# Gated-recurrence, attention and feed-forward backbone with modulated layer normalisation

A Trainium2 kernel in Tile, and a series of changes to it. Each change is traced through the code, then its result is given.

The kernel keeps 640 tokens as five residual tiles `x[t]` of 128 rows in SBUF and passes them through recurrent mixers, an attention mixer and feed-forward blocks. Each fp32 operand of the large products is split into a high and a low float32r part, and `mm3` issues three TensorE matmuls into one PSUM bank. VectorE and ScalarE evacuate the banks, `fold` adds gated results into `x`, and `layer_norm` with `to_hidden` writes the next transposed hidden tile `h`. In the recurrent mixer, `intra` handles products within a tile, `chain` steps the state over 64-token chunks, and `inter` adds the state's contribution to the bank `o`. Pools with a fixed number of slots per tag bound the buffers; tracked reads and writes order the engines, and `tc.issue_after` adds scheduling edges on one engine.

## The inputs

The reference program's inputs, by name, type and shape:

~~~text
x_prompt: float32 [1, 128, 1024]
x_sample: float32 [1, 512, 1024]
state_hgrn: float32 [1, 1, 2, 4, 128, 128]
state_gla: float32 [1, 1, 2, 4, 64, 128]
cache_k: float32 [1, 1, 128, 4, 64]
cache_v: float32 [1, 1, 128, 4, 64]
c: float32 [1, 1024]
c_ctx: float32 [1024]
w_mod: float32 [2, 1024, 9216]
b_mod: float32 [2, 9216]
ln_g: float32 [2, 3, 1024]
ln_b: float32 [2, 3, 1024]
ffn_w1: float32 [2, 2, 1024, 2816]
ffn_w3: float32 [2, 2, 1024, 2816]
ffn_w2: float32 [2, 2, 2816, 1024]
w_in_ab: float32 [1, 1024, 4128]
hgrn_lb: float32 [2, 2, 512]
gla_gate_up: float32 [1, 2, 16, 256]
gla_gate_b: float32 [1, 2, 256]
norm_a: float32 [1, 128]
norm_b: float32 [1, 128]
w_out_ab: float32 [1, 1024, 1024]
w_qkv_c: float32 [1, 1024, 1536]
sink_c: float32 [1, 16]
w_out_c: float32 [1, 1024, 1024]
~~~

## The kernel

This version passes the check below. Parts that the changes do not touch are left out, as marked.

~~~python
import math
from contextlib import ExitStack, nullcontext
import numpy as np
import concourse.bass as bass
import concourse.tile as tile
from concourse import mybir
from concourse._compat import with_exitstack
F32 = mybir.dt.float32
F32R = mybir.dt.float32r
BF16 = mybir.dt.bfloat16
U8 = mybir.dt.uint8
AF = mybir.ActivationFunctionType
ALU = mybir.AluOpType
AX = mybir.AxisListType
P = 128
D = 1024
KT = D // P
NTT = 5
NTOK = NTT * P
FF = 2816
FT = FF // P
ALPHA = 4.0 ** 0.25
LN_EPS = 1e-5
RMS_EPS = 1e-6
DOWN = {1: (0, 1), 3: (2,), 4: (3, 4), 6: (5, 6), 8: (7, 8), 10: (9, 10)}
DOWN_DIRECT = {4: (0, 1, 2, 3), 9: (4, 5, 6, 7, 8), 10: (9, 10)}
PLAIN = 2
HALF = NTOK // 2
NCH = NTOK // 64
@with_exitstack
def tile_backbone(ctx, tc, A):
    nc = tc.nc
    PS = bass.MemoryType.PSUM
    const = ctx.enter_context(tc.tile_pool(name="const", bufs=1))
    xp = ctx.enter_context(tc.tile_pool(name="xp", bufs=1))
    hp = ctx.enter_context(tc.tile_pool(name="hp", bufs=1))
    gp = ctx.enter_context(tc.tile_pool(name="gp", bufs=1))
    lnp = ctx.enter_context(tc.tile_pool(name="lnp", bufs=2))
    rawp = ctx.enter_context(tc.tile_pool(name="rawp", bufs=2))
    wp = ctx.enter_context(tc.tile_pool(name="wp", bufs=4))
    sm = ctx.enter_context(tc.tile_pool(name="sm", bufs=4))
    pst = ctx.enter_context(tc.tile_pool(name="pst", bufs=2, space=PS))
    def cload(name, shape, src, dt=F32):
        t = const.tile(shape, dt, name=name)
        nc.gpsimd.dma_start(t, src)
        return t
    self32 = lnp.tile([4, 2, P], F32, tag="hf", name="self32")
    nc.sync.dma_start(self32, A["sel"])
    ident = cload("ident", [P, P], A["ident"])
    x = [xp.tile([P, D], F32, name=f"x{t}") for t in range(NTT)]
    sel = const.tile([4, 2, P], F32R, name="sel")
    nc.scalar.copy(sel, self32)
    mhalf = const.tile([P, 8], F32, name="mhalf")
# ... lines 54 to 56 left out
    modc = [const.tile([P, 2, 72], F32, name=f"modc{l}") for l in range(2)]
    state = {}
    def after_pow(on=True):
        return tc.issue_after(state["pow"]) if on and "pow" in state else nullcontext()
    def pow_mhalf(dst, src, n):
        state["pow"] = nc.gpsimd.tensor_tensor(dst, src, mhalf[:, 0:n], op=ALU.pow).ins
    def split(raw, dst):
        nc.scalar.copy(dst[:, 0], raw)
        nc.vector.tensor_tensor(dst[:, 1], raw, dst[:, 0].bitcast(F32), op=ALU.subtract)
    def wunit(src, pool=None):
        raw = rawp.tile([P, D], F32, tag="raw", name="raw")
        nc.sync.dma_start(raw, src)
        w = (pool or wp).tile([P, 2, D], F32R, tag="w", name="w")
        split(raw, w)
        return w
    def mm3(out, lhi, llo, rhi, rlo, start, stop, **kw):
        nc.tensor.matmul(out, lhi, rhi, start=start, stop=False, **kw)
        nc.tensor.matmul(out, lhi, rlo, start=False, stop=False, **kw)
        nc.tensor.matmul(out, llo, rhi, start=False, stop=stop, **kw)
    hcur = {}
    def new_h():
        hcur["h"] = hp.tile([P, 2, KT, NTOK], F32R, tag="h", name="h")
    def mod_dot(l, ch, raw, cb, mp, vs=(0, 1)):
        for v in vs:
            j = mp.tile([P, D], BF16, tag="junk", name="junk")
            nc.vector.scalar_tensor_tensor(j, raw, 1.0, cb[v], op0=ALU.mult, op1=ALU.mult,
                                           accum_out=modc[l][:, v, ch:ch + 1])
    def mod_chunk(l, ch, cb, mp):
        raw = lnp.tile([P, D], F32, tag="hf", name="mraw")
        with after_pow():
            nc.sync.dma_start(raw, A["wmod"][l, ch])
        mod_dot(l, ch, raw, cb, mp)
    def mod_part_done(l, part):
        sl = slice(part * 8, part * 8 + 8)
        for v in range(2):
            nc.vector.tensor_tensor(modc[l][:, v, sl], modc[l][:, v, sl], bmod[:, l, sl], op=ALU.add)
    def gate_tile(l, part, half, pool=None):
        g = gp.tile([P, 2, D], F32, tag="gate", name="gate")
        gs = sm.tile([P, 8, 2, 2], F32R, tag="gs", name="gs", bufs=1)
# ... lines 96 to 99 left out
        for q in range(2):
            if pool is None:
                row = lnp.tile([4, 512], F32R, tag="hf", name="grow")
            else:
                row = pool.tile([4, 512], F32R, tag="junk", name="grow")
            pt = pst.tile([4, 512], F32, tag="t", name="gpt")
# ... lines 106 to 109 left out
            for v in range(2):
                ps = pst.tile([P, 512], F32, tag="t", name="gps")
# ... lines 112 to 114 left out
    abc = [const.tile([P, 2, 2, KT], F32, name=f"abc{i}") for i in range(2)]
    def affine_cols(i, l, part_shift, part_scale, ln):
        ab = abc[i]
        for v in range(2):
            s = modc[l][:, v, part_scale * 8:part_scale * 8 + 8]
            sh = modc[l][:, v, part_shift * 8:part_shift * 8 + 8]
            gcol, bcol = lncol[:, 0, ln], lncol[:, 1, ln]
            nc.vector.scalar_tensor_tensor(ab[:, v, 0], s, 1.0, gcol, op0=ALU.add, op1=ALU.mult)
            nc.vector.scalar_tensor_tensor(ab[:, v, 1], s, 1.0, bcol, op0=ALU.add, op1=ALU.mult)
            nc.vector.tensor_tensor(ab[:, v, 1], ab[:, v, 1], sh, op=ALU.add)
        return ab
    def to_hidden(t, src, ab, quarters=(0, 1)):
# ... lines 127 to 129 left out
        hf = lnp.tile([P, KT, P], F32, tag="hf", name="hf")
        for q in quarters:
            ps = pst.tile([P, 4, P], F32, tag="t", name="trps")
# ... lines 133 to 135 left out
            for i in range(4):
                k = q * 4 + i
                nc.scalar.activation(hf[:, k], ps[:, i], AF.Identity,
                                     bias=ab[:, v, 1, k:k + 1], scale=ab[:, v, 0, k:k + 1])
            qs = slice(q * 4, q * 4 + 4)
            hi = h[:, 0, qs, sl]
            if q == 0 and len(quarters) == 2:
                nc.scalar.copy(hi, hf[:, qs])
            else:
                nc.vector.tensor_copy(hi, hf[:, qs])
            nc.vector.tensor_tensor(h[:, 1, qs, sl], hf[:, qs], hi.bitcast(F32), op=ALU.subtract)
    def ln_rows(ln, pool, tag, bufs):
        rows = []
        for i in range(2):
            t = pool.tile([P, D], F32, tag=tag, name="lnbc", bufs=bufs)
# ... lines 151 to 154 left out
    def half_stats(t, dh):
        if t not in stats:
            stats[t] = sm.tile([P, 2, 6], F32, tag=f"bst{t}", name=f"bst{t}", bufs=1)
        nc.vector.bn_stats(stats[t][:, dh], x[t][:, dh * 512:(dh + 1) * 512])
    def layer_norm(t, ab, rows=None, out=None, hidden=True):
        xt = x[t]
        mv = sm.tile([P, 2], F32, tag="mv", name="mv")
        ve = sm.tile([P, 1], F32, tag="ve", name="ve")
        if t in stats:
            nc.vector.bn_aggr(mv, stats.pop(t))
            nc.vector.tensor_scalar(ve, mv[:, 1:2], LN_EPS, None, op0=ALU.add)
        else:
            nm = sm.tile([P, 1], F32, tag="nmr", name="nmr")
            j = rows[2].tile([P, D], BF16, tag="junk", name="junk")
            nc.scalar.activation(j, xt, AF.Copy, accum_out=mv[:, 0:1])
            nc.vector.tensor_scalar(nm, mv[:, 0:1], -1.0 / D, None, op0=ALU.mult)
            nc.vector.tensor_scalar(mv[:, 0:1], mv[:, 0:1], 1.0 / D, None, op0=ALU.mult)
            j = rows[2].tile([P, D], BF16, tag="junk", name="junk")
            nc.scalar.activation(j, xt, AF.Square, bias=nm, accum_out=mv[:, 1:2])
            nc.vector.tensor_scalar(ve, mv[:, 1:2], 1.0 / D, LN_EPS, op0=ALU.mult, op1=ALU.add)
        rs = sm.tile([P, 1], F32, tag="rs", name="rs")
        pow_mhalf(rs, ve, 1)
        if out is None:
            nm = sm.tile([P, 1], F32, tag="nmr", name="nmr")
            nc.vector.tensor_scalar(nm, mv[:, 0:1], rs, -1.0, op0=ALU.mult, op1=ALU.mult)
            for h in range(2):
                sl = slice(h * 512, h * 512 + 512)
                nc.scalar.activation(xt[:, sl], xt[:, sl], AF.Identity, bias=nm, scale=rs)
            if hidden:
                to_hidden(t, xt, ab)
            return
        for h in range(2):
            sl = slice(h * 512, h * 512 + 512)
            nc.vector.scalar_tensor_tensor(xt[:, sl], xt[:, sl], mv[:, 0:1], rows[0][:, sl],
                                           op0=ALU.subtract, op1=ALU.mult)
        for h in range(2):
            sl = slice(h * 512, h * 512 + 512)
            if t < 4:
                nc.scalar.activation(xt[:, sl], xt[:, sl], AF.Copy, scale=rs)
                nc.gpsimd.tensor_tensor(xt[:, sl], xt[:, sl], rows[1][:, sl], op=ALU.add)
            else:
                nc.vector.scalar_tensor_tensor(xt[:, sl], xt[:, sl], rs, rows[1][:, sl], op0=ALU.mult, op1=ALU.add)
            nc.sync.dma_start(out[:, sl], xt[:, sl])
    def ln_affine(ln):
        rows = {}
        def one(i, t):
            if i not in rows:
                rows[i] = lnp.tile([P, D], F32, tag="hf", name="lnbc")
# ... lines 203 to 207 left out
    def fold(t, dh, ps, gate, first, last, eng=None):
        sl = slice(dh * 512, dh * 512 + 512)
        v = 1 if t == 4 else 0
        tmp = sm.tile([P, 512], F32, tag="ftmp", name="ftmp", bufs=2)
        state["dve"] = nc.vector.tensor_tensor(tmp, ps, gate[:, v, sl], op=ALU.mult).ins
        if first:
            nc.vector.scalar_tensor_tensor(x[t][:, sl], x[t][:, sl], ALPHA, tmp, op0=ALU.mult, op1=ALU.add)
        else:
            (eng or nc.vector).tensor_tensor(x[t][:, sl], x[t][:, sl], tmp, op=ALU.add)
        if last:
            half_stats(t, dh)
    def start(cp, gq, psu, raws, product):
        early = {(0, 4): 0, (1, 1): 1, (1, 2): 2}
        crow = lnp.tile([4, D], F32, tag="hf", name="crow")
        nc.sync.dma_start(crow, A["crow"])
        cc = sm.tile([P, KT, 2], F32, tag="cc", name="cc", bufs=1)
        nc.scalar.dma_start(cc, A["ccol"])
        flat = [wp.tile([P, 2, D], F32R, tag="w", name="wst").rearrange("p a b -> p (a b)") for _ in range(4)]
        flat += [gq.tile([P, 2 * 2 * NTOK], F32R, tag="g", name="gst")[:, :2 * D] for _ in range(4)]
        scale, shift = [], []
        for q in range(2):
            for i in range(2):
                f = flat[q * 4 + 2 * i].bitcast(F32).rearrange("p (a b) -> p a b", a=2)
                ch = 8 + q * 4 + 2 * i
                nc.sync.dma_start(f, A["wmod"][0, ch:ch + 2].rearrange("a p d -> p a d"))
                scale += [f[:, 0], f[:, 1]]
                f = flat[q * 4 + 2 * i + 1].bitcast(F32).rearrange("p (a b) -> p a b", a=4)
                nc.sync.dma_start(f, A["wshift"][q, 4 * i:4 * i + 4].rearrange("a p d -> p a d"))
                shift += [f[:, k] for k in range(4)]
            if q == 0:
                for t in range(NTT):
                    nc.sync.dma_start(x[t], A["x"][t * P:(t + 1) * P, :])
            raws(q)
        cb = []
        for v in range(2):
            t = cp.tile([P, D], F32, tag="cb", name="cb", bufs=2)
            for q in range(2):
                ps = psu.tile([P, 512], F32, tag="u", name="cbps")
# ... lines 246 to 251 left out
        for q in range(2):
            ps = psu.tile([P, 512], F32, tag="u", name="mps")
# ... lines 254 to 259 left out
            row = lnp.tile([2, 512], F32, tag="hf", name="mrow")
            nc.scalar.copy(row, ps[0:2])
            pt = pst.tile([P, 4, 2], F32, tag="t", name="mpt")
# ... lines 263 to 276 left out
    lbr = const.tile([P, 2, 2, 4], F32, name="lbr")
    nc.gpsimd.dma_start(lbr, A["hgrn_lb"])
    lb = const.tile([P, 2, 2, 4], F32, name="lb")
    mx = sm.tile([P, 2, 4], F32, tag="lbm", name="lbm")
# ... lines 281 to 288 left out
    def ffn_direct(li, gate_spec, fillers, nxt, ln):
        with ExitStack() as c2:
            rawp2 = c2.enter_context(tc.tile_pool(name="rawp2", bufs=2))
            gq = c2.enter_context(tc.tile_pool(name="gq", bufs=6))
            et = c2.enter_context(tc.tile_pool(name="et", bufs=2))
            cp = c2.enter_context(tc.tile_pool(name="cp", bufs=1))
            psu = c2.enter_context(tc.tile_pool(name="psu", bufs=6, space=PS))
            cb = []
            for v in range(2 if li > 0 else 0):
                t = cp.tile([P, D], F32, tag="cb", name="cb", bufs=2)
# ... lines 299 to 304 left out
            def rawtile(src):
                count["raw"] += 1
                t = (rawp if count["raw"] % 4 in (1, 2) else rawp2).tile([P, D], F32, tag="raw", name="raw")
# ... lines 308 to 312 left out
            def wsplit(raw, home=None):
                if home is None:
                    w = wp.tile([P, 2, D], F32R, tag="w", name="w")
                else:
                    w = home.tile([P, 2, 2, NTOK], F32R, tag="g", name="gw").rearrange("p a b c -> p (a b c)")
# ... lines 318 to 320 left out
            NP = FT // 2
# ... lines 322 to 330 left out
            def up(p, gt):
# ... lines 332 to 337 left out
                def part(g, i, j):
                    w = unit(i, j)
                    for m in range(2):
                        if j == 0:
                            banks[g, i, m] = psu.tile([P, 512], F32, tag="u", name="aps")
                        for k in range(4):
                            o = m * 512 + k * P
                            r = h[:, :, 4 * j + k, g * HALF:(g + 1) * HALF]
                            mm3(banks[g, i, m][:, :HALF], w[:, 0, o:o + P], w[:, 1, o:o + P], r[:, 0], r[:, 1],
                                j + k == 0, j == 1 and k == 3)
# ... lines 348 to 366 left out
                for n, (g, i) in enumerate(order):
                    for j in range(1 if n < early else 0, 2):
                        part(g, i, j)
                    v = et.tile([P, HALF], F32, tag="s", name="s")
# ... lines 371 to 383 left out
            def down(pairs, gs):
                n = len(pairs)
                for dh in range(2):
                    banks = [psu.tile([P, 512], F32, tag="u", name="bps") for _ in range(NTT)]
# ... lines 388 to 396 left out
            def down_last(pairs, gs):
# ... lines 398 to 404 left out
                for t in range(NTT):
                    for dh in range(2):
                        bank = psu.tile([P, 512], F32, tag="u", name="bps")
# ... lines 408 to 414 left out
            def product(n):
                if n == 0:
                    gts[0] = gq.tile([P, 2, 2, NTOK], F32R, tag="g", name="g")
# ... lines 418 to 421 left out
            for p in range(NP):
                if p not in gts:
                    gts[p] = gq.tile([P, 2, 2, NTOK], F32R, tag="g", name="g")
# ... lines 425 to 435 left out
    def ffn_last(li, gate_spec, ln, outs):
        with ExitStack() as c2:
            rawp2 = c2.enter_context(tc.tile_pool(name="rawp2", bufs=2))
            tq = c2.enter_context(tc.tile_pool(name="tq", bufs=1))
            gq = c2.enter_context(tc.tile_pool(name="gq", bufs=2))
            et = c2.enter_context(tc.tile_pool(name="et", bufs=1))
            cp = c2.enter_context(tc.tile_pool(name="cp", bufs=1))
            psu = c2.enter_context(tc.tile_pool(name="psu", bufs=6, space=PS))
            count = {"raw": 0}
            def rawtile(src):
                count["raw"] += 1
                t = (rawp if count["raw"] % 4 in (1, 2) else rawp2).tile([P, D], F32, tag="raw", name="raw")
# ... lines 448 to 450 left out
            tt = tq.tile([P, 6 * 4 * HALF], F32R, tag="t", name="tt").rearrange("p (j a k n) -> p j a k n", j=3, a=2, k=4)
            R = {"B11": h[:, :, 0:4, 0:HALF], "B21": h[:, :, 4:8, 0:HALF], "B22": h[:, :, 4:8, HALF:],
                 "T1": h[:, :, 0:4, HALF:], "T2": tt[:, 0], "T3": tt[:, 1], "T4": tt[:, 2]}
            def wsplit(raw):
                w = wp.tile([P, 2, D], F32R, tag="w", name="w")
                split(raw, w)
                return w
            def temp(tag="m"):
                return et.tile([P, HALF], F32, tag=tag, name=tag, bufs=4 if tag == "m" else 2)
# ... lines 460 to 487 left out
            def plain(p, gt, extra):
# ... lines 489 to 493 left out
                def part(g, i, j):
                    w = ws[i, j]
                    for m in range(2):
                        if j == 0:
                            banks[g, i, m] = psu.tile([P, 512], F32, tag="u", name="aps")
                        for k in range(4):
                            o = m * 512 + k * P
                            r = h[:, :, 4 * j + k, g * HALF:(g + 1) * HALF]
                            mm3(banks[g, i, m][:, :HALF], w[:, 0, o:o + P], w[:, 1, o:o + P], r[:, 0], r[:, 1],
                                j + k == 0, j == 1 and k == 3)
# ... lines 504 to 514 left out
            def pair(p, gt, lead):
# ... lines 516 to 518 left out
                X, Y, Z = {}, {}, {}
                def comb(dst, a, b, op):
                    (nc.vector if lead else nc.gpsimd).tensor_tensor(dst, a, b, op=op)
                def prods(banks, w, name, start):
                    for m in range(2):
                        if start:
                            banks[m] = psu.tile([P, 512], F32, tag="u", name="aps")
                        r = R[name]
                        for k in range(4):
                            o = m * 512 + k * P
                            mm3(banks[m][:, :HALF], w[:, 0, o:o + P], w[:, 1, o:o + P], r[:, 0, k], r[:, 1, k],
                                start and k == 0, k == 3, skip_group_check=True)
                def add(dst, a, b, op=ALU.add):
                    nc.vector.tensor_tensor(dst, a, b, op=op)
                def hidden(a, b, i, j):
# ... lines 534 to 591 left out
            NP = FT // 2
            def down(pairs, gs):
# ... lines 594 to 600 left out
                def part(t, dh, s):
                    if s == 0:
                        banks[t, dh] = psu.tile([P, 512], F32, tag="u", name="bps")
                    w, g = us[dh][s], gs[s]
                    for i in range(2):
                        o = i * 512
                        mm3(banks[t, dh], g[:, 0, i, t * P:(t + 1) * P], g[:, 1, i, t * P:(t + 1) * P],
                            w[:, 0, o:o + 512], w[:, 1, o:o + 512], s + i == 0, s == n - 1 and i == 1)
                if last:
                    order = [(t, dh) for t in range(NTT) for dh in range(2)]
                else:
                    order = [(t, dh) for dh in range(2) for t in range(NTT)]
                early = 0 if n == 1 else 2 if last else 4
                for t, dh in order[:early]:
                    part(t, dh, 0)
                for i, (t, dh) in enumerate(order):
                    for s in range(1 if i < early else 0, n):
                        part(t, dh, s)
                    pool = dh == 0 if last else n > 1 or i % 2 == 0
                    fold(t, dh, banks[t, dh], gates[0], pairs[0] == 0, last and t == 4, nc.gpsimd if pool else None)
                    if last and dh == 1:
                        layer_norm(t, None, rows, outs[t])
            gts = {}
            gates = []
            for p in range(NP):
                gts[p] = gt = gq.tile([P, 2, 2, NTOK], F32R, tag="g", name="g")
# ... lines 627 to 638 left out
    def mods(l, parts):
        fl = []
        for p in parts:
            for ch in range(8):
                def f(cb, cp, l=l, p=p, ch=ch):
                    mod_chunk(l, p * 8 + ch, cb, cp)
                    if ch == 7:
                        mod_part_done(l, p)
                fl.append(f)
        return fl
    def out_proj(src, blocks, gate, first, psp, tag, last=False, ab=None, home=None, ready=()):
        us = {kt: wunit(src[kt]) for kt in ready}
        order = [(t, dh) for t in range(NTT) for dh in range(2)]
        nopen = 2 if ready else 0
        banks = {}
        def part(t, dh, kts, ots, start, stop):
            if start:
                banks[t, dh] = psp.tile([P, 512], F32, tag=tag, name="ops")
            sl = slice(t * P, (t + 1) * P)
            for i, kt in enumerate(kts):
                hi, lo = ots[kt]
                mm3(banks[t, dh], hi[:, sl], lo[:, sl], us[kt][:, 0, dh * 512:dh * 512 + 512],
                    us[kt][:, 1, dh * 512:dh * 512 + 512], start and i == 0, stop and i == len(kts) - 1)
        for t, dh in order[:nopen]:
            part(t, dh, list(ready), ready, True, False)
        yield
        if last:
            ab = ab()
            new_h()
        ots = blocks()
        for kt in ots:
            if kt not in us:
                us[kt] = wunit(src[kt], home() if home else None)
        for i, (t, dh) in enumerate(order):
            part(t, dh, [kt for kt in ots if i >= nopen or kt not in ready], ots, i >= nopen, True)
            fold(t, dh, banks[t, dh], gate, first, last)
            if last and dh == 1:
                layer_norm(t, ab)
    def proj_fm(w, psp, tag, evac, groups=(0, 1)):
        h = hcur["h"]
        for g in groups:
            sl = slice(g * HALF, (g + 1) * HALF)
            ps = psp.tile([P, 512], F32, tag=tag, name="pps")
            for k in range(KT):
                mm3(ps[:, :HALF], w[:, 0, k * P:(k + 1) * P], w[:, 1, k * P:(k + 1) * P],
                    h[:, 0, k, sl], h[:, 1, k, sl], k == 0, k == KT - 1)
            evac(ps[:, :HALF], g * HALF, HALF)
    def proj_tm(ws, psp, tag, evac, tiles=range(NTT)):
        h = hcur["h"]
        for t in tiles:
            ps = psp.tile([P, 512], F32, tag=tag, name="pps")
            for k in range(KT):
                w = ws[k // 4]
                o = (k % 4) * 256
                mm3(ps[:, :256], h[:, 0, k, t * P:(t + 1) * P], h[:, 1, k, t * P:(t + 1) * P],
                    w[:, 0, o:o + 256], w[:, 1, o:o + 256], k == 0, k == KT - 1)
            evac(ps[:, :256], t)
    def mixer_ab(nxt, ln):
        with ExitStack() as c2:
            c1 = c2.enter_context(tc.tile_pool(name="mc1", bufs=1))
            tp = c2.enter_context(tc.tile_pool(name="mtp", bufs=1))
            vsp = c2.enter_context(tc.tile_pool(name="vsp", bufs=1))
            c3 = c2.enter_context(ExitStack())
            ep = c3.enter_context(tc.tile_pool(name="mep", bufs=1))
            psp = c2.enter_context(tc.tile_pool(name="psp", bufs=2, space=PS))
            psc = c2.enter_context(tc.tile_pool(name="psc", bufs=2, space=PS))
            pso = c2.enter_context(tc.tile_pool(name="pso", bufs=2, space=PS))
            masks, ats = [], []
            rsm = c1.tile([P, NTOK + 64], BF16, name="rsm")
            nrm = c1.tile([P, 2], F32, name="nrm")
            gub = c1.tile([P, 2, 2], F32, name="gub")
# ... lines 710 to 712 left out
            def setup_tiles():
                nc.gpsimd.memset(rsm, 1.0)
                nc.gpsimd.memset(rsm.rearrange("p (c t) -> p c t", t=64)[:, :, 0:1], 0.0)
                for d in range(2):
                    m = c1.tile([P, 512], U8, name=f"mk{d}")
                    mf = lnp.tile([P, 512], F32, tag="hf", name="mf")
# ... lines 719 to 721 left out
                for d in range(2):
                    a = c1.tile([P, 512], F32, name=f"ats{d}")
# ... lines 724 to 727 left out
            def scan_unit(q, k, la, d, scale):
# ... lines 729 to 736 left out
                qd = tp.tile([P, NTOK], F32, tag="qd", name="qd", bufs=4)
                nc.scalar.activation(qd, la, AF.Exp, scale=scale)
                nc.vector.tensor_tensor(qd, qd, q, op=ALU.mult)
                ki = ep.tile([P, NTOK], F32, tag="ki", name="ki", bufs=2)
                nc.scalar.activation(ki, la, AF.Exp, scale=-scale)
                nc.vector.tensor_tensor(ki, ki, k, op=ALU.mult)
                eb = tp.tile([P, NCH], F32, tag="eb", name="eb", bufs=4)
                nc.scalar.activation(eb, bv[:, :, last], AF.Exp, scale=scale)
                ku = ep.tile([P, NTOK], F32, tag="ku", name="ku", bufs=1)
# ... lines 746 to 749 left out
                kt = ep.tile([P, NTT, P], F32, tag="kt", name="kt", bufs=3)
                for q4, n in ((0, 4), (4, 1)):
                    ps = pst.tile([P, 4, P], F32, tag="t", name="kps")
# ... lines 753 to 755 left out
                    nc.scalar.copy(kt[:, q4:q4 + n], ps[:, :n])
                return qd, ki, kt, eb
            def intra(units, r0, rn, v, h, t0, n):
                banks = [psc.tile([P, 4, P], F32, tag="c", name="atps") for _ in range(2)]
                ins = None
                for d in (1, 0):
                    qd, ki = units[d][0], units[d][1]
                    with tc.issue_after(ins) if ins else nullcontext():
                        for i in range(n):
                            sl = slice((t0 + i) * P, (t0 + i + 1) * P)
                            last = nc.tensor.matmul(banks[d][:, i], ki[r0:r0 + rn, sl], qd[r0:r0 + rn, sl],
                                                    start=i == 0, stop=i == n - 1, skip_group_check=True).ins
                    ins = last
                for d in (1, 0):
                    nc.vector.copy_predicated(ats[d][:, :n * P], masks[d][:, :n * P],
                                              banks[d][:, :n].rearrange("p a b -> p (a b)"))
                att = tp.tile([P, 4, P], F32, tag="att", name="att", bufs=2)
                nc.vector.tensor_tensor(att[:, :n].rearrange("p a b -> p (a b)"),
                                        ats[0][:, :n * P], ats[1][:, :n * P], op=ALU.add)
                o = pso.tile([P, 4, P], F32, tag="o", name="o")
                def put():
                    for i in range(n):
                        nc.tensor.matmul(o[:, i], att[:, i], v[:, t0 + i, h * P:(h + 1) * P], start=i == 0,
                                         stop=False, skip_group_check=True)
                return o, put
            def chain(order, d, S, heads, unit, done):
                _, _, kt, eb = unit
                upd_chunks = order if done is not None else order[:-1]
                upd, states = {}, {}
                banks = [psc.tile([P, 4, P], F32, tag="c", name="ups") for _ in range(2)]
                ins = None
                for par in (1, 0):
                    cs = [c for c in upd_chunks if c % 2 == par]
                    ps = banks[par]
                    rows = slice(par * 64, par * 64 + 64)
                    with tc.issue_after(ins) if ins else nullcontext():
                        for i, c in enumerate(cs):
                            for (r0, rn, h, v) in heads:
                                last = nc.tensor.matmul(ps[r0:r0 + rn, i], kt[rows, c // 2, r0:r0 + rn],
                                                        v[rows, c // 2, h * P:(h + 1) * P],
                                                        start=i == 0, stop=i == len(cs) - 1,
                                                        skip_group_check=True).ins
                            upd[c] = ps[:, i]
                    ins = last if cs else ins
                state["ups"] = ins
                for c in order:
                    states[c] = S
                    if c in upd:
                        Sn = tp.tile([P, P], F32, tag="S", name="Sn", bufs=11)
                        if S is None:
                            nc.vector.tensor_copy(Sn, upd[c])
                        else:
                            nc.vector.scalar_tensor_tensor(Sn, S, eb[:, c:c + 1], upd[c], op0=ALU.mult, op1=ALU.add)
                        S = Sn
                if done is not None:
                    done(d, S)
                return states
            def inter(order, states, heads, unit, outs, t0):
                for c in order[::-1]:
                    if states[c] is None:
                        continue
                    for (r0, rn, h, v), o in zip(heads, outs):
                        p0 = (c % 2) * 64
                        nc.tensor.matmul(o[p0:p0 + 64, c // 2 - t0], unit[0][r0:r0 + rn, c * 64:c * 64 + 64],
                                         states[c][r0:r0 + rn], start=False, stop=False, skip_group_check=True)
            def finish(o, t0, n, h, sg, w, hi, lo):
                sq = tp.tile([P, 4, P], F32, tag="att", name="sq", bufs=2)
                nc.scalar.activation(sq[:, :n], o[:, :n], AF.Square)
                ss = sm.tile([P, 4], F32, tag="ss", name="ss")
                nc.vector.tensor_reduce(ss[:, :n], sq[:, :n], op=ALU.add, axis=AX.X)
                nc.vector.tensor_scalar(ss[:, :n], ss[:, :n], 1.0 / P, RMS_EPS, op0=ALU.mult, op1=ALU.add)
                rs = sm.tile([P, 4], F32, tag="rs4", name="rs4")
                pow_mhalf(rs[:, :n], ss[:, :n], n)
                on = tp.tile([P, 4, P], F32, tag="att", name="on", bufs=2)
                nc.vector.tensor_tensor(on[:, :n], o[:, :n], rs[:, :n].unsqueeze(2).to_broadcast([P, n, P]),
                                        op=ALU.mult)
                nc.vector.tensor_tensor(on[:, :n], on[:, :n], sg[:, t0:t0 + n, h * P:(h + 1) * P], op=ALU.mult)
                tps = pst.tile([P, 4, P], F32, tag="t", name="otps")
                for i in range(n):
                    nc.tensor.transpose(tps[:, i], on[:, i], ident)
                sl = slice(t0 * P, (t0 + n) * P)
                src = tps[:, :n].rearrange("p a b -> p (a b)")
                nc.scalar.activation(hi[:, sl], src, AF.Copy, scale=w)
                nc.vector.scalar_tensor_tensor(lo[:, sl], src, w, hi[:, sl].bitcast(F32), op0=ALU.mult,
                                               op1=ALU.subtract)
# ... lines 841 to 849 left out
            def silu(dst, ps):
                nc.scalar.activation(dst, ps, AF.Abs)
                nc.scalar.activation(dst, dst, AF.Exp, scale=-1.0)
                nc.scalar.activation(dst, dst, AF.Ln, bias=1.0)
                nc.vector.scalar_tensor_tensor(dst, ps, 0.0, dst, op0=ALU.min, op1=ALU.subtract)
                nc.scalar.activation(dst, dst, AF.Exp)
                return nc.vector.tensor_tensor(dst, dst, ps, op=ALU.mult).ins
            def V(pi):
                v = vsl[pi] = vsp.tile([P, NTT, 256], F32, tag="vv", name="v", bufs=3)
                ws = [wunit(A["win_tm"][pi * 4 + i]) for i in range(2)]
                def value_evac(ps, t):
                    if pi >= 2:
                        nc.scalar.copy(v[:, t], ps)
                        return
                    with tc.issue_after(silu(v[:, t], ps)):
                        if pi == 1:
                            aff[5 + t]()
                proj_tm(ws, psp, "p", value_evac)
            def SG(pi):
                sg = sgl[pi] = vsp.tile([P, NTT, 256], F32, tag="vv", name="sg", bufs=3)
                ws = [wunit(A["win_tm"][pi * 4 + 2 + i]) for i in range(2)]
                def gate_evac(ps, t):
                    with tc.issue_after(silu(sg[:, t], ps)):
                        if pi == 0:
                            aff[t]()
                proj_tm(ws, psp, "p", gate_evac)
            def PA(h):
                s0 = tp.tile([P, 2, P], F32, tag="s0", name="s0", bufs=2)
                nc.gpsimd.dma_start(s0, A["state_hgrn"][:, h].rearrange("s p e -> p s e"))
                st0[h] = s0
                ks, las, fs, mns, todo = [], [], [], [], []
                for d in range(2):
                    w = wunit(A["win_fm"][h * 3 + d])
                    f = tp.tile([P, NTOK], F32, tag="f", name="f", bufs=2)
                    mn = ep.tile([P, NTOK], F32, tag="ku" if d == 0 else "q", name="mn", bufs=1)
                    def ev(ps, o, n, f=f, mn=mn):
                        nc.scalar.activation(f[:, o:o + n], ps, AF.Abs)
                        nc.vector.tensor_scalar(mn[:, o:o + n], ps, 0.0, None, op0=ALU.min)
                    if h == 0:
                        proj_fm(w, psp, "p", ev, (0,))
                        todo.append((w, ev))
                    else:
                        proj_fm(w, psp, "p", ev)
                    fs.append(f)
                    mns.append(mn)
                for w, ev in todo:
                    proj_fm(w, psp, "p", ev, (1,))
                if h == 0:
                    setup()
                for d in range(2):
                    f = fs[d]
                    nc.scalar.activation(f, f, AF.Exp, scale=-1.0)
                    nc.scalar.activation(f, f, AF.Ln, bias=1.0)
                    nc.vector.tensor_tensor(f, mns[d], f, op=ALU.subtract)
                    nc.scalar.activation(f, f, AF.Exp)
                    nc.vector.tensor_scalar(f, f, lb[:, 1, d, h:h + 1], lb[:, 0, d, h:h + 1],
                                            op0=ALU.mult, op1=ALU.add)
                    k = tp.tile([P, NTOK], F32, tag="k", name="k", bufs=2)
                    nc.scalar.activation(k, f, AF.Identity, scale=-1.0, bias=1.0)
                    ks.append(k)
                    las.append(f)
                w = wunit(A["win_fm"][h * 3 + 2])
                q = ep.tile([P, NTOK], F32, tag="q", name="q", bufs=1)
                proj_fm(w, psp, "p", lambda ps, o, n: nc.scalar.copy(q[:, o:o + n], ps))
                for d in range(2):
                    nc.scalar.activation(las[d], las[d], AF.Ln)
                un[h] = [scan_unit(q, ks[d], las[d], d, 1.0) for d in range(2)]
            def PB(pj):
                s0 = tp.tile([P, 2, P], F32, tag="s0", name="s0", bufs=2)
# ... lines 919 to 922 left out
                gup = ep.tile([P, 2, P], F32, tag="gup", name="gup", bufs=1)
                nc.gpsimd.dma_start(gup, A["gate_up"][:, :, pj * P:(pj + 1) * P].rearrange("s p n -> p s n"))
                if pj == 0:
                    w = wunit(A["win_fm"][16])
                    keep["bz"] = lnp.tile([P, NTOK], F32, tag="hf", name="bz")
                    proj_fm(w, psp, "p", lambda ps, o, n: nc.scalar.copy(keep["bz"][:, o:o + n], ps))
                las, mns = [], []
                for d in range(2):
                    la = tp.tile([P, NTOK], F32, tag="f", name="la", bufs=2)
                    mn = ep.tile([P, NTOK], F32, tag="ku" if d == 0 else "q", name="mn", bufs=1)
                    for g in range(2):
                        sl = slice(g * HALF, (g + 1) * HALF)
                        ps = psp.tile([P, 512], F32, tag="p", name="lps")
# ... lines 936 to 948 left out
                k = tp.tile([P, NTOK], F32, tag="k", name="k", bufs=2)
                proj_fm(w, psp, "p", lambda ps, o, n: nc.scalar.copy(k[:, o:o + n], ps))
                w = wunit(A["win_fm"][12 + pj * 2])
                q = ep.tile([P, NTOK], F32, tag="q", name="q", bufs=1)
                proj_fm(w, psp, "p", lambda ps, o, n: nc.scalar.activation(q[:, o:o + n], ps, AF.Copy, scale=0.125))
                un[4 + pj] = [scan_unit(q, k, las[d], d, 1.0 / 16.0) for d in range(2)]
            def heads_of(u):
                if u < 4:
                    return [(0, P, u % 2, vsl[u // 2])]
                return [(0, 64, 0, vsl[u - 2]), (64, 64, 1, vsl[u - 2])]
# ... lines 959 to 966 left out
            def C(u, sample):
                t0, n, order = (0, 4, samp) if sample else (4, 1, prom)
                heads = heads_of(u)
                outs = [intra(un[u], r0, rn, v, h, t0, n) for (r0, rn, h, v) in heads]
                states = [chain(order[d], d, st0[u][:, d] if sample else None, heads, un[u][d],
                                None if sample else saver(u)) for d in range(2)]
                with tc.issue_after(state["ups"]):
                    for _, put in outs:
                        put()
                outs = [o for o, _ in outs]
                with tc.issue_after(state["ups"]):
                    inter(order[0], states[0], heads, un[u][0], outs, t0)
                inter(order[1], states[1], heads, un[u][1], outs, t0)
                opened[u, sample] = outs
            def F(u, sample):
                pi = u // 2 if u < 4 else u - 2
                t0, n = (0, 4) if sample else (4, 1)
                if pi not in ots:
                    ots[pi] = {}
                    tags = ("f", "k", "f", "k") if pi == 3 else ("ot",) * 4
                    for h in range(2):
                        ots[pi][2 * pi + h] = [tp.tile([P, NTOK], F32R, tag=tags[2 * h + i], name="ot",
                                                       bufs=2 if pi == 3 else 4) for i in range(2)]
                for (r0, rn, h, v), o in zip(heads_of(u), opened.pop((u, sample))):
                    finish(o, t0, n, h, sgl[pi], nrm[:, pi // 2:pi // 2 + 1], *ots[pi][2 * pi + h])
            def DD(pi):
                for _ in out_proj(A["wout_ab"], lambda: ots[pi], keep["gate"], pi == 0, psp, "p"):
                    pass
            def CF(u, sample):
                C(u, sample)
                F(u, sample)
# ... lines 998 to 1000 left out
            SG(0)
            C(0, True)
# ... lines 1003 to 1030 left out
            last = out_proj(A["wout_ab"], lambda: {**ots[2], **ots[3]}, keep["gate"], False, psp, "p", True,
                            lambda: affine_cols(*nxt), lambda: keep["home"], ots[2])
            next(last)
            F(5, True)
            CF(5, False)
            c3.close()
            keep["home"] = c3.enter_context(tc.tile_pool(name="wlast", bufs=2))
            for _ in last:
                pass
    def mixer_c(nxt, ln):
        with ExitStack() as c2:
            c1 = c2.enter_context(tc.tile_pool(name="cc1", bufs=1))
            tp = c2.enter_context(tc.tile_pool(name="ctp", bufs=1))
            psu = c2.enter_context(tc.tile_pool(name="psu", bufs=6, space=PS))
            tab = c1.tile([P, 2, 4, 64], F32, name="tab")
            nc.gpsimd.dma_start(tab, A["rope"])
            mkl = tp.tile([P, 2, P], F32, tag="qst", name="mkl", bufs=1)
            nc.gpsimd.dma_start(mkl, A["mask_c"])
            mk = c1.tile([P, 2, P], BF16, name="mk")
            nc.vector.tensor_copy(mk, mkl)
            idb = c1.tile([P, P], BF16, name="idb")
            nc.vector.tensor_copy(idb, ident)
            idr = c1.tile([P, P], F32R, name="idr")
            nc.vector.tensor_copy(idr, ident)
            snk = c1.tile([P, 2, 16], F32, name="snk")
            nc.gpsimd.dma_start(snk[:, 0], A["sink"].unsqueeze(0).to_broadcast([P, 16]))
            nc.vector.tensor_scalar(snk[:, 1], snk[:, 0], -1.0, None, op0=ALU.mult)
            kS = c1.tile([P, 4, 2, 6, P], F32R, name="kS")
            vt = c1.tile([P, 6, 256], F32, name="vt")
            POS = {0: 0, 1: 1, 2: 2, "c": 3, 3: 4, "p": 5}
            def rope(dst, ps, t):
                cos = tab[:, 0, t:t + 1].to_broadcast([P, 4, 64])
                nc.vector.tensor_tensor(dst, ps, cos, op=ALU.mult)
                tmp = tp.tile([P, 4, 64], F32, tag="rt", name="rt", bufs=2)
# ... lines 1065 to 1071 left out
            def keys(kr, pos):
                ks = tp.tile([P, 4, 2, P], F32R, tag="pr", name="kst", bufs=2)
# ... lines 1074 to 1077 left out
                for q in range(2):
                    ps = pst.tile([P, 4, P], F32R, tag="t", name="ktp")
# ... lines 1080 to 1083 left out
            kc = tp.tile([P, 4, 64], F32, tag="kr", name="kc", bufs=2)
# ... lines 1085 to 1088 left out
            def k_evac(ps, t):
                kr = tp.tile([P, 4, 64], F32, tag="kr", name="kr", bufs=2)
# ... lines 1091 to 1111 left out
            def stage_a(u):
# ... lines 1113 to 1116 left out
                ps = psu.tile([P, 512], F32, tag="u", name="qps")
# ... lines 1118 to 1123 left out
                qr = tp.tile([P, 4, 64], F32, tag="qr", name="qr", bufs=1)
# ... lines 1125 to 1128 left out
                qs = tp.tile([P, 4, P], F32R, tag="qst", name="qst", bufs=1)
# ... lines 1130 to 1132 left out
            def stage_a2(u):
                qs = qsts.pop(u)
                tps = pst.tile([P, 4, P], F32R, tag="t", name="qtp")
                for i in range(4):
                    nc.tensor.transpose(tps[:, i], qs[:, i], idr)
                qSs[u] = tp.tile([P, 4, P], F32R, tag="qS", name="qS", bufs=3)
                nc.scalar.copy(qSs[u], tps)
            def stage_b(u, e):
                j, t = divmod(u, NTT)
                blks = blocks[t]
                W = len(blks) * P
# ... lines 1144 to 1150 left out
                pr = tp.tile([P, 2, 512], F32, tag="pr", name="pr", bufs=2)
                prs[u, e] = pr
                mx = sm.tile([P, 2], F32, tag="mx", name="mx")
                banks = []
                for i in range(2):
                    ps = psu.tile([P, 512], F32, tag="u", name="sps")
# ... lines 1157 to 1172 left out
                nm = sm.tile([P, 2], F32, tag="nm", name="nm")
                nc.vector.scalar_tensor_tensor(nm, mx, -0.125, nsk, op0=ALU.mult, op1=ALU.min)
                es = sm.tile([P, 2], F32, tag="es", name="es")
                nc.vector.tensor_tensor(es, psk, nm, op=ALU.add)
                nc.scalar.activation(es, es, AF.Exp)
                rsum = sm.tile([P, 2], F32, tag="rsum", name="rsum")
# ... lines 1179 to 1185 left out
            def stage_c(u, e):
                nb = len(blocks[u % NTT])
                pr = prs.pop((u, e))
                pT = tp.tile([P, 4, 2, P], F32, tag="pT", name="pT", bufs=3)
                for i in range(2):
                    tps = psu.tile([P, 4, P], F32, tag="u", name="ptp")
# ... lines 1192 to 1195 left out
            def stage_c2(u):
# ... lines 1197 to 1200 left out
                po = psu.tile([P, 512], F32, tag="u", name="po")
# ... lines 1202 to 1207 left out
                ot = tp.tile([P, 2, 2, P], F32R, tag="ot", name="ot", bufs=2)
# ... lines 1209 to 1211 left out
            def stage_d(u):
# ... lines 1213 to 1219 left out
                for dh in range(2):
                    ps = psu.tile([P, 512], F32, tag="u", name="ops")
# ... lines 1222 to 1227 left out
            NU = 4 * NTT
# ... lines 1229 to 1256 left out
_OUTS = [("y_prompt", (128, 1024)), ("y_sample", (512, 1024)), ("new_hgrn", (2, 4, 128, 128)),
         ("new_gla", (2, 4, 64, 128)), ("new_k", (128, 4, 64)), ("new_v", (128, 4, 64))]
def _layout(i):
# ... lines 1260 to 1321 left out
    a["mask_fb"] = f(np.stack([np.tile(same & (m <= l), (1, 4)), np.tile(same & (m >= l), (1, 4))]))
# ... lines 1323 to 1333 left out
def kernel(**inputs):
# ... lines 1335 to 1338 left out
    A = {}
    for name, arr in _layout({k: np.asarray(v) for k, v in inputs.items()}).items():
        arrays[f"in_{name}"] = arr
        A[name] = nc.dram_tensor(f"in_{name}", arr.shape, mybir.dt.from_np(arr.dtype), kind="ExternalInput").ap()
    for name, shape in _OUTS:
        A[name] = nc.dram_tensor(f"out_{name}", shape, F32, kind="ExternalOutput").ap()
# ... lines 1345 to 1352 left out
~~~

## The check

Each version is built for the chip and then run in the instruction-level simulator with its race detector on. The run must end, and the outputs must be finite and agree with the reference within bounds. A version can fail by a data race (a PSUM bank conflict among them), a semaphore race, a deadlock, NaN or inf, wrong values, a read of memory that it has not written, or a refusal by the build. The simulator fills memory that was never written with NaN and refuses most reads of bytes that still belong to an earlier tile. Tile gives a tile its slot at its first write; tiles of one tag take their slots in the order in which the code first writes them, while other ready work may be reordered; a deadlock over slots is found when the kernel is built.

## Change 1, to the kernel above

~~~diff
--- before.py
+++ after.py
@@ -990,8 +990,7 @@
                 for (r0, rn, h, v), o in zip(heads_of(u), opened.pop((u, sample))):
                     finish(o, t0, n, h, sgl[pi], nrm[:, pi // 2:pi // 2 + 1], *ots[pi][2 * pi + h])
             def DD(pi):
-                for _ in out_proj(A["wout_ab"], lambda: ots[pi], keep["gate"], pi == 0, psp, "p"):
-                    pass
+                out_proj(A["wout_ab"], ots[pi], keep["gate"], pi == 0, psp, "p")
             def CF(u, sample):
                 C(u, sample)
                 F(u, sample)
~~~

The change makes `DD` call `out_proj` once as a plain statement, passing `ots[pi]` itself where it looped over the call and passed a lambda. Two things are to be checked: whether the body of `out_proj`, with its matmuls and `fold` calls into `x`, is executed by that bare call, and whether the value passed as `blocks` has the type that `out_proj` uses it as.

The body of `out_proj` contains a bare `yield` after its opening loop, so the function is a generator. Calling it builds a generator object and executes none of its lines until something iterates over that object. `DD` now calls it as a statement and drops the object: no `wunit` loads `src[kt]`, no `mm3` writes a `psp` bank, and no `fold` touches `x`.

The second argument is used as `ots = blocks()`, and `DD` now passes `ots[pi]`, the dictionary that `F` fills. Calling a dictionary would raise an error in Python, so this is a second fault. It lies behind the `yield` in a body that is never entered, so the build goes through without meeting it.

The other printed call passes `{**ots[2], **ots[3]}` with `first` as `False`. The blocks of pairs 0 and 1 reach `x` only through `DD`, as does this mixer's `ALPHA` scaling, applied where `pi == 0`. Both are missing. `x` stays finite, and every later layer computes from a wrong residual.

Verdict: it gives wrong values.

Result: the version gave wrong values.

~~~text
output 0 (1, 128, 1024): relative error 5.837e-01 (under 2e-2 is asked for); farthest at (0, 41, 880): -3.2538788318634033 for 2.490795612335205
output 1 (1, 512, 1024): relative error 7.253e-01 (under 2e-2 is asked for); farthest at (0, 170, 694): 2.4529504776000977 for -4.077465534210205
output 2 (1, 1, 2, 4, 128, 128): relative error 2.791e-06 (under 2e-2 is asked for); farthest at (0, 0, 1, 3, 17, 14): 1.9191770553588867 for 1.9191945791244507
output 3 (1, 1, 2, 4, 64, 128): relative error 2.057e-06 (under 2e-2 is asked for); farthest at (0, 0, 1, 3, 63, 127): 44.369422912597656 for 44.36956787109375
output 4 (1, 1, 128, 4, 64): relative error 5.329e-01 (under 2e-2 is asked for); farthest at (0, 0, 4, 3, 10): 3.1511359214782715 for 0.21547691524028778
[cut]
~~~

## Change 2, to the kernel above

~~~diff
--- before.py
+++ after.py
@@ -756,48 +756,37 @@
                     nc.scalar.copy(kt[:, q4:q4 + n], ps[:, :n])
                 return qd, ki, kt, eb
             def intra(units, r0, rn, v, h, t0, n):
-                banks = [psc.tile([P, 4, P], F32, tag="c", name="atps") for _ in range(2)]
-                ins = None
-                for d in (1, 0):
+                for d in range(2):
                     qd, ki = units[d][0], units[d][1]
-                    with tc.issue_after(ins) if ins else nullcontext():
-                        for i in range(n):
-                            sl = slice((t0 + i) * P, (t0 + i + 1) * P)
-                            last = nc.tensor.matmul(banks[d][:, i], ki[r0:r0 + rn, sl], qd[r0:r0 + rn, sl],
-                                                    start=i == 0, stop=i == n - 1, skip_group_check=True).ins
-                    ins = last
-                for d in (1, 0):
+                    ps = psc.tile([P, 4, P], F32, tag="c", name="atps")
+                    for i in range(n):
+                        sl = slice((t0 + i) * P, (t0 + i + 1) * P)
+                        nc.tensor.matmul(ps[:, i], ki[r0:r0 + rn, sl], qd[r0:r0 + rn, sl], start=i == 0,
+                                         stop=i == n - 1, skip_group_check=True)
                     nc.vector.copy_predicated(ats[d][:, :n * P], masks[d][:, :n * P],
-                                              banks[d][:, :n].rearrange("p a b -> p (a b)"))
+                                              ps[:, :n].rearrange("p a b -> p (a b)"))
                 att = tp.tile([P, 4, P], F32, tag="att", name="att", bufs=2)
                 nc.vector.tensor_tensor(att[:, :n].rearrange("p a b -> p (a b)"),
                                         ats[0][:, :n * P], ats[1][:, :n * P], op=ALU.add)
                 o = pso.tile([P, 4, P], F32, tag="o", name="o")
-                def put():
-                    for i in range(n):
-                        nc.tensor.matmul(o[:, i], att[:, i], v[:, t0 + i, h * P:(h + 1) * P], start=i == 0,
-                                         stop=False, skip_group_check=True)
-                return o, put
+                for i in range(n):
+                    nc.tensor.matmul(o[:, i], att[:, i], v[:, t0 + i, h * P:(h + 1) * P], start=i == 0, stop=False,
+                                     skip_group_check=True)
+                return o
             def chain(order, d, S, heads, unit, done):
                 _, _, kt, eb = unit
                 upd_chunks = order if done is not None else order[:-1]
                 upd, states = {}, {}
-                banks = [psc.tile([P, 4, P], F32, tag="c", name="ups") for _ in range(2)]
-                ins = None
-                for par in (1, 0):
+                for par in range(2):
                     cs = [c for c in upd_chunks if c % 2 == par]
-                    ps = banks[par]
+                    ps = psc.tile([P, 4, P], F32, tag="c", name="ups")
                     rows = slice(par * 64, par * 64 + 64)
-                    with tc.issue_after(ins) if ins else nullcontext():
-                        for i, c in enumerate(cs):
-                            for (r0, rn, h, v) in heads:
-                                last = nc.tensor.matmul(ps[r0:r0 + rn, i], kt[rows, c // 2, r0:r0 + rn],
-                                                        v[rows, c // 2, h * P:(h + 1) * P],
-                                                        start=i == 0, stop=i == len(cs) - 1,
-                                                        skip_group_check=True).ins
-                            upd[c] = ps[:, i]
-                    ins = last if cs else ins
-                state["ups"] = ins
+                    for i, c in enumerate(cs):
+                        for (r0, rn, h, v) in heads:
+                            nc.tensor.matmul(ps[r0:r0 + rn, i], kt[rows, c // 2, r0:r0 + rn],
+                                             v[rows, c // 2, h * P:(h + 1) * P],
+                                             start=i == 0, stop=i == len(cs) - 1, skip_group_check=True)
+                        upd[c] = ps[:, i]
                 for c in order:
                     states[c] = S
                     if c in upd:
@@ -869,9 +858,9 @@
                 sg = sgl[pi] = vsp.tile([P, NTT, 256], F32, tag="vv", name="sg", bufs=3)
                 ws = [wunit(A["win_tm"][pi * 4 + 2 + i]) for i in range(2)]
                 def gate_evac(ps, t):
-                    with tc.issue_after(silu(sg[:, t], ps)):
-                        if pi == 0:
-                            aff[t]()
+                    silu(sg[:, t], ps)
+                    if pi == 0:
+                        aff[t]()
                 proj_tm(ws, psp, "p", gate_evac)
             def PA(h):
                 s0 = tp.tile([P, 2, P], F32, tag="s0", name="s0", bufs=2)
@@ -970,13 +959,8 @@
                 outs = [intra(un[u], r0, rn, v, h, t0, n) for (r0, rn, h, v) in heads]
                 states = [chain(order[d], d, st0[u][:, d] if sample else None, heads, un[u][d],
                                 None if sample else saver(u)) for d in range(2)]
-                with tc.issue_after(state["ups"]):
-                    for _, put in outs:
-                        put()
-                outs = [o for o, _ in outs]
-                with tc.issue_after(state["ups"]):
-                    inter(order[0], states[0], heads, un[u][0], outs, t0)
-                inter(order[1], states[1], heads, un[u][1], outs, t0)
+                for d in range(2):
+                    inter(order[d], states[d], heads, un[u][d], outs, t0)
                 opened[u, sample] = outs
             def F(u, sample):
                 pi = u // 2 if u < 4 else u - 2
~~~

The change allocates the `psc` banks of `intra` and `chain` one per pass, inlines `put`, and drops several `tc.issue_after` edges. Two things are to be checked: whether every `atps` and `ups` tile of tag `c` gets one of the two `psc` slots without a circular wait, and whether each `o` bank receives its `start` matmuls from `intra` before `inter` accumulates into it.

In `intra` each `atps` tile is filled by `n` matmuls and read once, by the `copy_predicated` that follows; its other operands hold no `psc` slot. `chain` fills two `ups` banks before any reader, exactly the two slots. Their readers are the `Sn` updates. A sample has eight chunks, so `order[:-1]` gives seven updates per direction against eleven `S` slots. The seven of `d` = 0 free both banks, and the matmuls of `d` = 1 refill them. Four updates take the remaining `S` slots. The fifth waits for `inter` on `order[0]`, ready TensorE work that reads `unit[0]`, the states of `d` = 0 and no `psc` bank. No circle closes.

Each `o` is four columns of 128 fp32, one bank. The matmul with `i` = 0 sets `start`, which by the Trainium skill's PSUM page clears the written-bits of the whole bank, so `i` = 1 to 3 overwrite. `inter` is traced after every `intra` of its `C` and writes the same bytes with `start=False`, so tracked dependencies keep it behind and it accumulates.

Verdict: it passes the check.

Result: the version passed the check.

## Change 3, on top of change 2

~~~diff
--- before.py
+++ after.py
@@ -72,7 +72,7 @@
     def mm3(out, lhi, llo, rhi, rlo, start, stop, **kw):
         nc.tensor.matmul(out, lhi, rhi, start=start, stop=False, **kw)
         nc.tensor.matmul(out, lhi, rlo, start=False, stop=False, **kw)
-        nc.tensor.matmul(out, llo, rhi, start=False, stop=stop, **kw)
+        state["mm"] = nc.tensor.matmul(out, llo, rhi, start=False, stop=stop, **kw).ins
     hcur = {}
     def new_h():
         hcur["h"] = hp.tile([P, 2, KT, NTOK], F32R, tag="h", name="h")
@@ -139,7 +139,7 @@
                                      bias=ab[:, v, 1, k:k + 1], scale=ab[:, v, 0, k:k + 1])
             qs = slice(q * 4, q * 4 + 4)
             hi = h[:, 0, qs, sl]
-            if q == 0 and len(quarters) == 2:
+            if q == 0 and (len(quarters) == 2 or t >= 3):
                 nc.scalar.copy(hi, hf[:, qs])
             else:
                 nc.vector.tensor_copy(hi, hf[:, qs])
@@ -189,11 +189,12 @@
                                            op0=ALU.subtract, op1=ALU.mult)
         for h in range(2):
             sl = slice(h * 512, h * 512 + 512)
-            if t < 4:
+            if t < 3:
                 nc.scalar.activation(xt[:, sl], xt[:, sl], AF.Copy, scale=rs)
                 nc.gpsimd.tensor_tensor(xt[:, sl], xt[:, sl], rows[1][:, sl], op=ALU.add)
             else:
-                nc.vector.scalar_tensor_tensor(xt[:, sl], xt[:, sl], rs, rows[1][:, sl], op0=ALU.mult, op1=ALU.add)
+                state["norm"] = nc.vector.scalar_tensor_tensor(xt[:, sl], xt[:, sl], rs, rows[1][:, sl], op0=ALU.mult,
+                                                               op1=ALU.add).ins
             nc.sync.dma_start(out[:, sl], xt[:, sl])
     def ln_affine(ln):
         rows = {}
@@ -226,14 +227,17 @@
         flat += [gq.tile([P, 2 * 2 * NTOK], F32R, tag="g", name="gst")[:, :2 * D] for _ in range(4)]
         scale, shift = [], []
         for q in range(2):
-            for i in range(2):
-                f = flat[q * 4 + 2 * i].bitcast(F32).rearrange("p (a b) -> p a b", a=2)
-                ch = 8 + q * 4 + 2 * i
-                nc.sync.dma_start(f, A["wmod"][0, ch:ch + 2].rearrange("a p d -> p a d"))
-                scale += [f[:, 0], f[:, 1]]
-                f = flat[q * 4 + 2 * i + 1].bitcast(F32).rearrange("p (a b) -> p a b", a=4)
-                nc.sync.dma_start(f, A["wshift"][q, 4 * i:4 * i + 4].rearrange("a p d -> p a d"))
-                shift += [f[:, k] for k in range(4)]
+            for n, i in (("scale", 0), ("shift", 0), ("shift", 1), ("scale", 1)):
+                f = flat[q * 4 + 2 * i + (n == "shift")].bitcast(F32)
+                if n == "scale":
+                    f = f.rearrange("p (a b) -> p a b", a=2)
+                    ch = 8 + q * 4 + 2 * i
+                    nc.sync.dma_start(f, A["wmod"][0, ch:ch + 2].rearrange("a p d -> p a d"))
+                    scale += [f[:, 0], f[:, 1]]
+                else:
+                    f = f.rearrange("p (a b) -> p a b", a=4)
+                    nc.sync.dma_start(f, A["wshift"][q, 4 * i:4 * i + 4].rearrange("a p d -> p a d"))
+                    shift += [f[:, k] for k in range(4)]
             if q == 0:
                 for t in range(NTT):
                     nc.sync.dma_start(x[t], A["x"][t * P:(t + 1) * P, :])
@@ -610,14 +614,17 @@
                     order = [(t, dh) for t in range(NTT) for dh in range(2)]
                 else:
                     order = [(t, dh) for dh in range(2) for t in range(NTT)]
-                early = 0 if n == 1 else 2 if last else 4
+                early = 0 if n == 1 else 3 if last else 4
                 for t, dh in order[:early]:
                     part(t, dh, 0)
                 for i, (t, dh) in enumerate(order):
                     for s in range(1 if i < early else 0, n):
-                        part(t, dh, s)
-                    pool = dh == 0 if last else n > 1 or i % 2 == 0
-                    fold(t, dh, banks[t, dh], gates[0], pairs[0] == 0, last and t == 4, nc.gpsimd if pool else None)
+                        with tc.issue_after(state["mm"]) if last else nullcontext():
+                            part(t, dh, s)
+                    pool = dh == 0 and t < 4 if last else n > 1 or i % 2 == 0
+                    with tc.issue_after(state["norm"]) if "norm" in state and dh == 1 else nullcontext():
+                        fold(t, dh, banks[t, dh], gates[0], pairs[0] == 0, last and t >= 3,
+                             nc.gpsimd if pool else None)
                     if last and dh == 1:
                         layer_norm(t, None, rows, outs[t])
             gts = {}
@@ -858,9 +865,9 @@
                 sg = sgl[pi] = vsp.tile([P, NTT, 256], F32, tag="vv", name="sg", bufs=3)
                 ws = [wunit(A["win_tm"][pi * 4 + 2 + i]) for i in range(2)]
                 def gate_evac(ps, t):
-                    silu(sg[:, t], ps)
-                    if pi == 0:
-                        aff[t]()
+                    with tc.issue_after(silu(sg[:, t], ps)):
+                        if pi == 0:
+                            aff[t]()
                 proj_tm(ws, psp, "p", gate_evac)
             def PA(h):
                 s0 = tp.tile([P, 2, P], F32, tag="s0", name="s0", bufs=2)
~~~

The change reorders loads in `start`, moves some `to_hidden`, `fold` and `layer_norm` work between engines, and adds ordering edges and a third early bank in `down`. Two things are to be checked: whether the edges from `state["mm"]` and `state["norm"]` leave every `psu` and `ftmp` tile a slot without a circular wait, and whether `stats[3]` covers both final halves of `x[3]` before `bn_aggr`.

The last `down` walks ten banks tile by tile and opens three early. `state["mm"]` is the matmul traced just before, so its edges only hold TensorE to code order. With six `psu` slots, bank k+6 needs bank k, freed by the `tmp` multiply of its `fold`, whose matmuls come earlier in that order. Each of the two `ftmp` slots is freed by the `x[t]` add of its own fold. `state["norm"]` is first set by `layer_norm` of tile 3, so only fold (4, 1) gets that edge. The norm needs folds (3, 0) and (3, 1), while bank (4, 1) is the tenth and last, so no circle forms.

For `t` = 3, `last and t >= 3` is true at both values of `dh`, so `half_stats` covers columns 0 to 511 and 512 to 1023, each after its add. At `dh` = 0 the add runs on GpSimd, and the tracked read of `x[3]` makes `bn_stats` wait. `layer_norm` follows `dh` = 1 and pops a full tile.

The loop in `start` keeps the same `flat` indices and the same list order. The edge in `gate_evac` is the one that the kernel above has.

Verdict: it passes the check.

Result: the version passed the check.

## Change 4, on top of change 2

~~~diff
--- before.py
+++ after.py
@@ -847,20 +847,20 @@
                 v = vsl[pi] = vsp.tile([P, NTT, 256], F32, tag="vv", name="v", bufs=3)
                 ws = [wunit(A["win_tm"][pi * 4 + i]) for i in range(2)]
                 def value_evac(ps, t):
-                    if pi >= 2:
+                    if pi < 2:
+                        silu(v[:, t], ps)
+                    else:
                         nc.scalar.copy(v[:, t], ps)
-                        return
-                    with tc.issue_after(silu(v[:, t], ps)):
-                        if pi == 1:
-                            aff[5 + t]()
+                    if pi == 1:
+                        aff[5 + t]()
                 proj_tm(ws, psp, "p", value_evac)
             def SG(pi):
                 sg = sgl[pi] = vsp.tile([P, NTT, 256], F32, tag="vv", name="sg", bufs=3)
                 ws = [wunit(A["win_tm"][pi * 4 + 2 + i]) for i in range(2)]
                 def gate_evac(ps, t):
-                    silu(sg[:, t], ps)
-                    if pi == 0:
-                        aff[t]()
+                    with tc.issue_after(silu(sg[:, t], ps)):
+                        if pi == 0:
+                            aff[t]()
                 proj_tm(ws, psp, "p", gate_evac)
             def PA(h):
                 s0 = tp.tile([P, 2, P], F32, tag="s0", name="s0", bufs=2)
~~~

The change takes `aff[5 + t]()` out of `tc.issue_after` in `value_evac` and puts `aff[t]()` under it in `gate_evac`. Two things are to be checked: whether data dependencies and `lnp` slots alone keep the `aff[5 + t]()` work correctly ordered, and whether `silu` hands `gate_evac` an instruction behind which `aff[t]()` can be queued without a circular wait.

`tc.issue_after` adds a build-time edge between instructions of one engine; it carries no tracked access. In `value_evac` at `pi == 1` the calls stay `silu(v[:, t], ps)` and then `aff[5 + t]()`, for `t` = 0 to 4 from `proj_tm`. Every tile access is therefore traced in the order of the version it starts from and gets the same read and write dependencies. `ln_affine` takes its rows from `lnp`, tag `hf`, with two slots, and first writes of a tag follow code order, which has not moved. Only a scheduling preference is lost.

`silu` ends in `return nc.vector.tensor_tensor(dst, dst, ps, op=ALU.mult).ins`, so `gate_evac` passes a VectorE instruction that is already traced. That multiply names only `dst` and `ps`. `sg` is the second `vv` tile, following the one of `V(0)`, and the tag has three slots, so its slot is free. `ps` is one of two `psp` banks, filled from `h` and the weights, and `silu` itself frees it. The multiply never waits on `aff[t]`, so the edge points one way and no circle closes.

Verdict: it passes the check.

Result: the version passed the check.

## Change 5, on top of change 4

~~~diff
--- before.py
+++ after.py
@@ -72,7 +72,7 @@
     def mm3(out, lhi, llo, rhi, rlo, start, stop, **kw):
         nc.tensor.matmul(out, lhi, rhi, start=start, stop=False, **kw)
         nc.tensor.matmul(out, lhi, rlo, start=False, stop=False, **kw)
-        nc.tensor.matmul(out, llo, rhi, start=False, stop=stop, **kw)
+        state["mm"] = nc.tensor.matmul(out, llo, rhi, start=False, stop=stop, **kw).ins
     hcur = {}
     def new_h():
         hcur["h"] = hp.tile([P, 2, KT, NTOK], F32R, tag="h", name="h")
@@ -646,33 +646,17 @@
                         mod_part_done(l, p)
                 fl.append(f)
         return fl
-    def out_proj(src, blocks, gate, first, psp, tag, last=False, ab=None, home=None, ready=()):
-        us = {kt: wunit(src[kt]) for kt in ready}
-        order = [(t, dh) for t in range(NTT) for dh in range(2)]
-        nopen = 2 if ready else 0
-        banks = {}
-        def part(t, dh, kts, ots, start, stop):
-            if start:
-                banks[t, dh] = psp.tile([P, 512], F32, tag=tag, name="ops")
+    def out_proj(src, ots, gate, first, psp, tag, last=False, ab=None, home=None):
+        us = {kt: wunit(src[kt], home if i < 2 else None) for i, kt in enumerate(ots)}
+        for t in range(NTT):
             sl = slice(t * P, (t + 1) * P)
-            for i, kt in enumerate(kts):
-                hi, lo = ots[kt]
-                mm3(banks[t, dh], hi[:, sl], lo[:, sl], us[kt][:, 0, dh * 512:dh * 512 + 512],
-                    us[kt][:, 1, dh * 512:dh * 512 + 512], start and i == 0, stop and i == len(kts) - 1)
-        for t, dh in order[:nopen]:
-            part(t, dh, list(ready), ready, True, False)
-        yield
-        if last:
-            ab = ab()
-            new_h()
-        ots = blocks()
-        for kt in ots:
-            if kt not in us:
-                us[kt] = wunit(src[kt], home() if home else None)
-        for i, (t, dh) in enumerate(order):
-            part(t, dh, [kt for kt in ots if i >= nopen or kt not in ready], ots, i >= nopen, True)
-            fold(t, dh, banks[t, dh], gate, first, last)
-            if last and dh == 1:
+            for dh in range(2):
+                ps = psp.tile([P, 512], F32, tag=tag, name="ops")
+                for i, (kt, (hi, lo)) in enumerate(ots.items()):
+                    mm3(ps, hi[:, sl], lo[:, sl], us[kt][:, 0, dh * 512:dh * 512 + 512],
+                        us[kt][:, 1, dh * 512:dh * 512 + 512], i == 0, i == len(ots) - 1)
+                fold(t, dh, ps, gate, first, last)
+            if last:
                 layer_norm(t, ab)
     def proj_fm(w, psp, tag, evac, groups=(0, 1)):
         h = hcur["h"]
@@ -842,7 +826,7 @@
                 nc.scalar.activation(dst, dst, AF.Ln, bias=1.0)
                 nc.vector.scalar_tensor_tensor(dst, ps, 0.0, dst, op0=ALU.min, op1=ALU.subtract)
                 nc.scalar.activation(dst, dst, AF.Exp)
-                return nc.vector.tensor_tensor(dst, dst, ps, op=ALU.mult).ins
+                nc.vector.tensor_tensor(dst, dst, ps, op=ALU.mult)
             def V(pi):
                 v = vsl[pi] = vsp.tile([P, NTT, 256], F32, tag="vv", name="v", bufs=3)
                 ws = [wunit(A["win_tm"][pi * 4 + i]) for i in range(2)]
@@ -858,9 +842,9 @@
                 sg = sgl[pi] = vsp.tile([P, NTT, 256], F32, tag="vv", name="sg", bufs=3)
                 ws = [wunit(A["win_tm"][pi * 4 + 2 + i]) for i in range(2)]
                 def gate_evac(ps, t):
-                    with tc.issue_after(silu(sg[:, t], ps)):
-                        if pi == 0:
-                            aff[t]()
+                    silu(sg[:, t], ps)
+                    if pi == 0:
+                        aff[t]()
                 proj_tm(ws, psp, "p", gate_evac)
             def PA(h):
                 s0 = tp.tile([P, 2, P], F32, tag="s0", name="s0", bufs=2)
@@ -974,16 +958,15 @@
                 for (r0, rn, h, v), o in zip(heads_of(u), opened.pop((u, sample))):
                     finish(o, t0, n, h, sgl[pi], nrm[:, pi // 2:pi // 2 + 1], *ots[pi][2 * pi + h])
             def DD(pi):
-                for _ in out_proj(A["wout_ab"], lambda: ots[pi], keep["gate"], pi == 0, psp, "p"):
-                    pass
+                out_proj(A["wout_ab"], ots[pi], keep["gate"], pi == 0, psp, "p")
             def CF(u, sample):
                 C(u, sample)
                 F(u, sample)
             PA(0)
             keep["gate"] = gate_tile(0, 5, False)
             V(0)
+            C(0, True)
             SG(0)
-            C(0, True)
             F(0, True)
             CF(0, False)
             PA(1)
@@ -1012,15 +995,13 @@
             V(3)
             C(5, True)
             SG(3)
-            last = out_proj(A["wout_ab"], lambda: {**ots[2], **ots[3]}, keep["gate"], False, psp, "p", True,
-                            lambda: affine_cols(*nxt), lambda: keep["home"], ots[2])
-            next(last)
             F(5, True)
             CF(5, False)
+            ab = affine_cols(*nxt)
+            new_h()
             c3.close()
-            keep["home"] = c3.enter_context(tc.tile_pool(name="wlast", bufs=2))
-            for _ in last:
-                pass
+            home = c3.enter_context(tc.tile_pool(name="wlast", bufs=2))
+            out_proj(A["wout_ab"], {**ots[2], **ots[3]}, keep["gate"], False, psp, "p", True, ab, home)
     def mixer_c(nxt, ln):
         with ExitStack() as c2:
             c1 = c2.enter_context(tc.tile_pool(name="cc1", bufs=1))
~~~

The change turns `out_proj` into a plain function that loads all its weights first, drops the `silu` edges, and runs `C(0, True)` before `SG(0)`. Two things are to be checked: whether the four last weight tiles in `us` fit `home` and `wp` together, with `mep` no longer in use, and whether `C(0, True)` needs no result or slot that only `SG(0)` supplies.

The last call passes `{**ots[2], **ots[3]}`, four keys. `home if i < 2 else None` sends two weight tiles to `wlast`, which has two slots, and two to `wp`, which has four; the loop asks for no further weights. One `[P, 2, D]` tile takes 8,192 bytes per partition, so `wlast` takes 16,384. The printed tiles of `mep` (`ki`, `ku`, `kt`, `q`, `gup`) held 18,944. Their last readers are `intra` and `chain` inside `CF(5, False)`, ahead of `c3.close()`; afterwards `out_proj` reads `ots` from `mtp`, the gate from `gp`, and `x`. In `DD`, `home` is `None` and two tiles use `wp`. Without a `yield`, the bare call runs the body.

`C(0, True)` reads `un[0]` and `st0[0]`, set by `PA(0)`, and `vsl[0]`, set by `V(0)`. Its tiles come from `psc`, `pso` and `mtp`, while `SG(0)` takes its tiles from `psp`, `vsp`, `rawp`, `wp` and, through `aff`, `lnp`. `sgl[0]` is first read in `finish`, called by `F(0, True)`, which follows `SG(0)`. One `o` bank of two stays open meanwhile. `silu` now returns nothing, and neither evacuation function uses its result.

Verdict: it passes the check.

Result: the version passed the check.
